# A change to a kernel

A Trainium2 kernel in raw Bass. Each change is traced through the code before it is run; then its result is given, and at the end why.

## The inputs

From the reference program:

~~~python
D_MODEL = 1024
BATCH = 1
SEQ = 512
DEPTH = 1
HEAD_DIM = 64
SWA_Q_HEADS = 8
SWA_KV_HEADS = 2
SWA_WINDOW = 128
FOX_HEADS = 8
BLOCK = 128
ROPE_THETA = 10000.0
N_EXPERTS = 32
TOP_K = 4
D_FF_EXPERT = D_MODEL
SWIGLU_LIMIT = 7.0
SWIGLU_ALPHA = 1.702
EPS = 1e-6
NEG = -1e30
ATTN_SCALE = HEAD_DIM ** -0.5
SWA_Q_W = SWA_Q_HEADS * HEAD_DIM
SWA_KV_W = SWA_KV_HEADS * HEAD_DIM
FOX_W = FOX_HEADS * HEAD_DIM
IN_SPLITS = (SWA_Q_W, SWA_KV_W, SWA_KV_W, FOX_W, FOX_W, FOX_W, FOX_HEADS, 2 * D_MODEL)
IN_W = SWA_Q_W + 2 * SWA_KV_W + 3 * FOX_W + FOX_HEADS + 2 * D_MODEL
kernel_name = "hybrid_swa_sink_fox_moe_block"
_drawn_inputs = setup_inputs
def setup_inputs(seed: int = 0) -> dict:
    key = jax.random.key(seed)
    ks = jax.random.split(key, 24)
    f32 = jnp.float32
    def nrm(k, shape, scale):
        return jax.random.normal(k, shape, f32) * scale
    L = DEPTH
    return {
        "x": nrm(ks[0], (BATCH, SEQ, D_MODEL), 1.0),
        "positions": (jnp.arange(SEQ, dtype=jnp.int32)[None, :]
                      + jax.random.randint(ks[1], (BATCH, 1), 0, 4096, dtype=jnp.int32)),
        "norm1_g": 1.0 + nrm(ks[2], (L, D_MODEL), 0.02),
        "w_in": nrm(ks[3], (L, D_MODEL, IN_W), D_MODEL ** -0.5),
        "b_forget": 3.0 + nrm(ks[4], (L, FOX_HEADS), 0.5),
        "b_gate": nrm(ks[5], (L, 2 * D_MODEL), 0.02),
        "q_norm_swa": 1.0 + nrm(ks[6], (L, HEAD_DIM), 0.02),
        "k_norm_swa": 1.0 + nrm(ks[7], (L, HEAD_DIM), 0.02),
        "sinks": nrm(ks[8], (L, SWA_Q_HEADS), 0.5),
        "q_norm_fox": 1.0 + nrm(ks[9], (L, HEAD_DIM), 0.02),
        "k_norm_fox": 1.0 + nrm(ks[10], (L, HEAD_DIM), 0.02),
        "w_o_swa": nrm(ks[11], (L, SWA_Q_W, D_MODEL), SWA_Q_W ** -0.5),
        "w_o_fox": nrm(ks[12], (L, FOX_W, D_MODEL), FOX_W ** -0.5),
        "w_out": nrm(ks[13], (L, D_MODEL, D_MODEL), D_MODEL ** -0.5),
        "norm2_g": 1.0 + nrm(ks[14], (L, D_MODEL), 0.02),
        "w_router": nrm(ks[15], (L, D_MODEL, N_EXPERTS), D_MODEL ** -0.5),
        "b_router": nrm(ks[16], (L, N_EXPERTS), 0.01),
        "w_gate_up": nrm(ks[17], (L, N_EXPERTS, D_MODEL, 2 * D_FF_EXPERT), D_MODEL ** -0.5),
        "b_gate_up": nrm(ks[18], (L, N_EXPERTS, 2 * D_FF_EXPERT), 0.01),
        "w_down": nrm(ks[19], (L, N_EXPERTS, D_FF_EXPERT, D_MODEL), D_FF_EXPERT ** -0.5),
        "b_down": nrm(ks[20], (L, N_EXPERTS, D_MODEL), 0.01),
    }
def setup_inputs(seed=0):
    import zlib
    import numpy as np
    out = dict(_drawn_inputs(seed))
    spreads = {}
    factors = {'b_gate': 4.408,
     'q_norm_swa': 3.457,
     'k_norm_swa': 3.969,
     'sinks': 31.057,
     'k_norm_fox': 3.563,
     'b_gate_up': 8.0,
     'b_down': 8.0}
    for name, (base, spread) in spreads.items():
        noise = np.random.default_rng([zlib.crc32(name.encode()), seed]).standard_normal(out[name].shape)
        drawn = base * np.exp(spread * noise) if base else spread * noise
        out[name] = __import__('jax').numpy.asarray(drawn.astype(out[name].dtype))
    for name, factor in factors.items():
        out[name] = (out[name] * factor).astype(out[name].dtype)
    return out
~~~

## The kernel

This version passes the check below. Parts that the changes do not touch are left out, as marked.

~~~python
from contextlib import ExitStack
import numpy as np
import concourse.bass as bass
from concourse import mybir
F32 = mybir.dt.float32
F32R = mybir.dt.float32r
BF16 = mybir.dt.bfloat16
I32 = mybir.dt.int32
ALU = mybir.AluOpType
ACT = mybir.ActivationFunctionType
AX = mybir.AxisListType
P = 128
HD = 64
ROPE_THETA = 10000.0
TOP_K = 4
LIMIT = 7.0
ALPHA = 1.702
EPS = 1e-6
NEG = -1e30
SCALE = HD ** -0.5
GW = 256
GROUP = 32
N_GROUPS = 3
SLOTS = GROUP * N_GROUPS
MAGIC = 12582912.0
TWO_PI = 2.0 * np.pi
# ... lines 27 to 29 left out
def bc(ap, axis, n):
    new = ap.unsqueeze(axis)
    shape = list(new.shape)
    shape[axis] = n
    return new.broadcast_to(shape)
def hybrid_block(nc, x, positions, norm1_g, w_in, b_forget, b_gate, q_norm_swa, k_norm_swa, sinks,
                 q_norm_fox, k_norm_fox, w_o_swa, w_o_fox, w_out, norm2_g, w_router, b_router,
                 w_gate_up, b_gate_up, w_down, b_down, out):
    T, D = x.shape[1:]
    NB, KD = T // P, D // P
    HF = b_forget.shape[1]
    HQ = sinks.shape[1]
    QW, FW = HQ * HD, HF * HD
    KV = (w_in.shape[2] - QW - 3 * FW - HF - 2 * D) // (2 * HD)
    KVW = KV * HD
    QKV = QW + 2 * KVW + 3 * FW
    E, F = w_gate_up.shape[1], w_down.shape[2]
    F2 = 2 * F
    assert (NB, KD, HQ, HF, KV, E, F, QKV) == (4, 8, 8, 8, 2, 32, 1024, 2304)
    KA, VA, QF = QW, QW + KVW, QW + 2 * KVW
    KF, VF = QF + FW, QF + 2 * FW
    FL, GATE = QKV, QKV + HF
    SWA_H, FOX_H = HQ + KV, 2 * HF
    N_QKV, N_GATE, N_O, N_OUT = QKV // GW, 2 * D // GW, D // GW, D // GW
    N_WIDE = N_QKV // 2
    QKV_OUT = N_WIDE + N_QKV % 2
    KH = KD // 2
    G_GATE, G_O = N_QKV, N_QKV + N_GATE
    G_OUT = G_O + N_O
    G_END = G_OUT + N_OUT
    SMALL, N_SMALL = 2 * GROUP, E // 2
    MAX_EXTRA = T * TOP_K // SMALL - 1
    LEVELS = -(-T // SMALL) - 1
    ITEMS = 2 * E + 2
    PAIRS = E // 2 - 1
    MAX_PAIRS = PAIRS + -(-MAX_EXTRA // 2)
# ... lines 66 to 70 left out
    with ExitStack() as ctx:
# ... lines 72 to 75 left out
            def __init__(self, size):
                self.start, self.end = Region.top, Region.top + size
                self.at = self.start
                Region.top = self.end
                assert self.end <= nc.sbuf_usable_end, (self.end, nc.sbuf_usable_end)
            def rewind(self, offset=0):
                self.at = self.start + offset
            def put(self, name, shape, dt=F32):
                size = int(np.prod(shape[1:])) * (2 if dt == BF16 else 4)
                t = nc.alloc_sbuf_tensor_at(name, shape, dt, offset=self.at)
                Region.offset[name] = self.at
                self.at += (size + 31) // 32 * 32
                assert self.at <= self.end, (name, self.at - self.end)
                return t
        def in_place_of(old, name, shape, dt=F32):
            return nc.alloc_sbuf_tensor_at(name, shape, dt, offset=Region.offset[old])
        K = 1024
# ... lines 93 to 168 left out
        HN = SWA_H + FOX_H
# ... lines 170 to 277 left out
        ps = ctx.enter_context(nc.psum_tensor("ps", [P, 8, 512], F32))
# ... lines 279 to 283 left out
        h2_dram = nc.dram_tensor("h2_dram", (T, D), F32, kind="Internal").ap()
# ... lines 285 to 293 left out
        def sem(name):
            return ctx.enter_context(nc.semaphore(name))
# ... lines 296 to 344 left out
        def groups(i):
            return N_GROUPS - i % 2
        def groups_before(i):
            return 3 * i - i // 2
        def lists_before(i):
            return 2 * i - i // 2
        def bigs_before(i):
            return i - i // 2
        def counted(per_pair, at, pair):
            return at if pair is None else pair * per_pair + at
        def gu_chunk(k):
            return gu_head[:, k, :] if k < 6 else gu_tail[:, k - 6, :]
        def dn_chunk(i, j):
            return (dn_odd0, dn_odd1)[j][:, :] if i % 2 else dn_even[:, j, :]
        def every_second(t):
            return slice(t // 2 * 2 * P + t % 2, (t // 2 + 1) * 2 * P, 2)
        def every_fourth(t):
            return slice(t // 4 * 4 * P + t % 4, (t // 4 + 1) * 4 * P, 4)
        units = [(c, b, h) for c in reversed(range(NB)) for b in (0, 1) for h in range(8)]
        NU = len(units)
        NP = NU // 2
        QKT = [(s, j) for s in range(4) for j in range((HQ // 2, KV, HF // 2, HF // 2)[s])]
        QKT_BANK = (4, 5, 2, 3)
        def turned(s, j):
            bank = ps[:, QKT_BANK[QKT.index((s, j)) % 4], :]
            return (qaT, kaT, qfT, kfT)[s][:, j, :], bank, (1.0, 1.0, g_fx[:, 0:1], g_fx[:, 1:2])[s]
        def width(n):
            c, fox, _ = units[n]
            return (c + 1) * P if fox else min(c + 1, 2) * P
        block = ctx.enter_context(nc.Block())
        @block.sync
        def _(sp):
# ... lines 377 to 412 left out
            def load_gu(e, q):
                src = w_gu_v[e, q] if isinstance(e, int) else w_gu_v[bass.ds(e, 1), q].rearrange("a p n -> (a p) n")
                two = gu_head[:, 2 * q:2 * q + 2, :] if q < 3 else gu_tail[:, :, :]
                sp.dma_start(two.rearrange("p a n -> p (a n)"), src).then_inc(gu_in[q], 16)
            def load_dn(e, i, j):
                src = w_dn_v[e, j] if isinstance(e, int) else w_dn_v[bass.ds(e, 1), j].rearrange("a p n -> (a p) n")
                sp.dma_start(dn_chunk(i, j), src).then_inc(dn_in[i % 2][j], 16)
# ... lines 420 to 438 left out
            def gu_free(q, i, pair=None):
                if q < KD // 2 - 1:
                    sp.wait_ge(gu_used[q], counted(2, i, pair))
                else:
                    sp.wait_ge(bank_done, counted(5, groups_before(i), pair))
# ... lines 444 to 446 left out
            sp.wait_ge(items_ready, 1)
            n_pairs = sp.value_load(pairs[0:1, 0:1], min_val=PAIRS, max_val=MAX_PAIRS)
            with sp.Fori(0, n_pairs) as pair:
                for i in (2, 3):
                    e = sp.value_load(experts[0:1, bass.ds(pair * 2 + i, 1)], min_val=0, max_val=E - 1)
# ... lines 452 to 458 left out
        def _(pool):
            steps = [0]
            def then(ins):
                steps[0] += 1
                ins.then_inc(pool_step, 1)
                pool.wait_ge(pool_step, steps[0])
# ... lines 465 to 520 left out
            def gather(small):
                g.indirect_dma_start(out=xg_a[:, :], out_offset=None, in_=h2_rows[:, :],
                                     in_offset=bass.IndirectOffsetOnAxis(ap=idx_g[:, 0:1], axis=0)).then_inc(xg_in, 16)
                if not small:
                    g.indirect_dma_start(out=xg_b[:, :], out_offset=None, in_=h2_rows[:, :],
                                         in_offset=bass.IndirectOffsetOnAxis(ap=idx_g[0:HD, 1:2], axis=0)).then_inc(xg_in, 16)
            def add_rows(i, pair=None):
                small = i % 2
                col = slice(i, i + 1) if pair is None else bass.ds(pair * 2 + i, 1)
                pool.wait_ge(consts, 1)
                pool.wait_ge(ya_ready, counted(2, i + 2, pair))
                if not small:
                    pool.wait_ge(yb_ready, counted(1, bigs_before(i) + 2, pair))
                n = 1 if small else 2
# ... lines 535 to 538 left out
                g.indirect_dma_start(out=out_rows[:, :],
                                     out_offset=bass.IndirectOffsetOnAxis(ap=idx_s[:, 0:1], axis=0),
                                     in_=y_a[:, :], in_offset=None, compute_op=ALU.add).then_inc(added, 16)
                if not small:
                    g.indirect_dma_start(out=out_rows[:, :],
                                         out_offset=bass.IndirectOffsetOnAxis(ap=idx_s[0:HD, 1:2], axis=0),
# ... lines 545 to 559 left out
            pool.wait_ge(items_ready, 1)
            n_pairs = pool.value_load(pairs[0:1, 0:1], min_val=PAIRS, max_val=MAX_PAIRS)
            with pool.Fori(0, n_pairs) as pair:
                for i in (1, 2):
                    pool.wait_ge(idx_ready, pair * 2 + (i + 3))
# ... lines 565 to 567 left out
                    add_rows(i - 1, pair)
            add_rows(0, n_pairs)
            add_rows(1, n_pairs)
        @block.scalar
        def _(act):
# ... lines 573 to 581 left out
            def split_high(g):
                act.wait_ge(stage_in[g % 2], stage_waits[g])
                if g >= 2:
                    act.wait_ge(group_done, g - 1)
                sc.copy(st_h[:, g % 2], st_w[:, g % 2]).then_inc(split_hi, 1)
# ... lines 587 to 643 left out
            def keep_even_turned(m):
                act.wait_ge(pT_ps, m + 1)
                if m >= 2:
                    act.wait_ge(pv_done, m - 1)
                sc.copy(pT_sb[:, 0, 0:width(m)], ps[:, 4, 0:width(m)]).then_inc(pT_even, 1)
            for n in range(NU):
                if n >= 2 and n % 2 == 0:
                    keep_even_turned(n - 2)
                act.wait_ge(shift, n // 2 + 1)
# ... lines 653 to 671 left out
            def keep_odd(k):
                act.wait_ge(h2T_ps, k + 1)
                sc.activation(h2T[:, k, :], ps[:, 5, :], ACT.Identity,
                              scale=vcol[:, 8 + k:9 + k]).then_inc(h2T_out[1], 1)
# ... lines 676 to 685 left out
            keep_odd(KD - 1)
            act.wait_ge(rstd_ready, 2)
            for c in range(NB):
                sc.activation(h2n[:, c, :], x_tok[:, c, :], ACT.Identity, scale=rstd[:, 1, c:c + 1]).then_inc(h2_ready, 1)
                if c == 1:
                    act.wait_ge(r_shifted, 1)
                    sc.activation(r_ex[:, :, :], r_ex[:, :, :], ACT.Exp).then_inc(r_exp, 1)
            act.wait_ge(gateT_ps, 1)
            sc.copy(gateT[:, :], ps[:, 5, 0:P]).then_inc(gateT_ready, 1)
            def keep_rows(i, pair=None):
                if i > 0:
                    act.wait_ge(gu_turned, counted(5, groups_before(i), pair))
                for n in range(groups(i)):
                    act.wait_ge(bank_done, counted(5, groups_before(i) + n + 1, pair))
                    sc.copy(gu_tok[:, n, :], ps[:, n, :]).then_inc(rows_kept, 1)
            def sigmoid(i, pair=None):
                s = slice(0, groups(i) * GROUP)
                act.wait_ge(g_ready, counted(2, i + 1, pair))
                if i > 0:
                    act.wait_ge(gs_ready, counted(2, i, pair))
                sc.activation(act_s[:, :, s], act_g[:, :, s], ACT.Sigmoid, scale=ALPHA).then_inc(sig_ready, 1)
            def weigh(i, pair=None):
                col = slice(i, i + 1) if pair is None else bass.ds(pair * 2 + i, 1)
                act.wait_ge(consts, 1)
                act.wait_ge(dn_used[1], counted(2, i + 1, pair))
                act.wait_ge(y_free, counted(2, i + 1, pair))
                if i % 2 == 0:
                    sc.activation(y_odd[:, :], ps[HD:P, 5, :], ACT.Identity,
                                  scale=gate_all[HD:P, col, 1:2].rearrange("p a n -> p (a n)")).then_inc(y_odd_ready, 1)
                sc.activation(y_a[:, :], ps[:, 4, :], ACT.Identity,
                              scale=gate_all[:, col, 0:1].rearrange("p a n -> p (a n)")).then_inc(ya_ready, 1)
            for c in range(NB):
                act.wait_ge(bdn_out, 2 * c + 2)
                act.dma_start(out[0, c * P:(c + 1) * P, :], x_tok[:, c, :]).then_inc(acc_set[c], 16)
            keep_rows(0)
            sigmoid(0)
            act.sem_inc(ya_ready, 1)
            act.wait_ge(items_ready, 1)
            n_pairs = act.value_load(pairs[0:1, 0:1], min_val=PAIRS, max_val=MAX_PAIRS)
            keep_rows(1)
            sigmoid(1)
            weigh(0)
            with act.Fori(0, n_pairs) as pair:
                for i in (2, 3):
                    keep_rows(i, pair)
                    sigmoid(i, pair)
                    weigh(i - 1, pair)
            weigh(1, n_pairs)
        @block.vector
        def _(dve):
            v = nc.vector
            steps = [0]
            def then(ins):
                steps[0] += 1
                ins.then_inc(dve_step, 1)
                dve.wait_ge(dve_step, steps[0])
            def split_low(g):
                dve.wait_ge(split_hi, g + 1)
                v.tensor_tensor(st_l[:, g % 2], st_w[:, g % 2], st_h[:, g % 2].bitcast(F32),
                                ALU.subtract).then_inc(split_lo, 1)
            dve.wait_ge(squared, NB)
            v.tensor_scalar(ssq[:, 0, :], ssq[:, 0, :], 1.0 / D, EPS, ALU.mult, ALU.add).then_inc(var_ready, 1)
            dve.wait_ge(rows_ps, 1)
            v.tensor_copy(vcol[:, :], ps[:, 6, 0:32]).then_inc(vcol_ready, 1)
            dve.wait_ge(rstd_ready, 1)
            for c in range(NB):
                v.tensor_scalar(hn_tok[:, c, :], x_tok[:, c, :], rstd[:, 0, c:c + 1], None, ALU.mult).then_inc(hn_ready, 1)
            split_low(0)
            dve.wait_ge(vcol_ready, 1)
            for k in range(KD):
                dve.wait_ge(hT_hi, k + 1)
                v.scalar_tensor_tensor(out=hT_l[:, k, :], in0=ps[:, k % 4, :], scalar=vcol[:, k:k + 1],
                                       in1=hT_h[:, k, :].bitcast(F32), op0=ALU.mult,
                                       op1=ALU.subtract).then_inc(hT_ready, 1)
            split_low(1)
            dve.wait_ge(wfl_hi, 1)
            v.tensor_tensor(wfl_hl[:, :, 32:64], wfl[:, :, :], wfl_hl[:, :, 0:32].bitcast(F32),
                            ALU.subtract).then_inc(wfl_ready, 1)
            dve.wait_ge(rows_ps, 2)
            v.tensor_copy(bgu[:, :, :].rearrange("p e j -> p j e"),
                          ps[:, 7, :].rearrange("p (j e) -> p j e", e=E)).then_inc(bgu_ready, 1)
            dve.wait_ge(consts, 1)
            v.tensor_reduce(eyes[:, :], ident[:, :].rearrange("p (a e) -> p e a", e=E), AX.X, ALU.add)
            row = tok_f[:, 0:1]
            for n in range(3):
                ins = v.tensor_scalar(above[:, n:n + 1], row, float(GROUP * (n + 1)), None, ALU.is_ge)
            then(ins)
# ... lines 773 to 864 left out
            def finish_block(u):
                c, b, _ = units[8 * u]
                dve.wait_ge(probs, 8 * u + 8)
                sums = den[:, 8 * u:8 * u + 8]
                if b == 0:
                    dve.wait_ge(snk_exp, u // 2 + 1)
                    then(v.tensor_tensor(sums, sums, snk[:, :], ALU.add))
                then(v.reciprocal(rden[:, 8 * u:8 * u + 8], sums))
                dve.wait_ge(pv_done, 8 * u + 8)
                v.tensor_tensor(o_tok[:, c, b * QW:(b + 1) * QW].rearrange("p (h d) -> p h d", d=HD),
                                ps[:, 6 + b, :].rearrange("p (h d) -> p h d", d=HD),
                                bc(rden[:, 8 * u:8 * u + 8], 2, HD), ALU.mult).then_inc(o_out, 1)
            for p in range(NP + 3):
                if p < NP:
# ... lines 879 to 887 left out
                    else:
                        v.tensor_scalar(nb[:, two], mx[:, two], -SCALE, None, ALU.mult).then_inc(shift, 1)
                    if b == 0 and h == 6:
                        dve.wait_ge(shift, p + 1)
                        v.tensor_tensor(snk[:, :], sink_bc[:, :], nb[:, n - 6:n + 2], ALU.add).then_inc(snk_in, 1)
                if 1 <= p <= NP:
# ... lines 894 to 897 left out
                    v.tensor_copy(pT_sb[:, 1, 0:width(m)], ps[:, 5, 0:width(m)]).then_inc(pT_odd, 1)
                if p >= 6 and (p - 6) % 4 == 0:
                    finish_block((p - 6) // 4)
            for k in range(KD):
# ... lines 902 to 904 left out
            def merge_low(j):
                dve.wait_ge(m_hi, j + 1)
                v.tensor_tensor(mT_l[:, j, :], merge_s[:, j % 2, :], mT_h[:, j, :].bitcast(F32),
                                ALU.subtract).then_inc(m_ready, 1)
# ... lines 909 to 928 left out
            def keep_even(k):
                dve.wait_ge(h2T_ps, k + 1)
                v.tensor_scalar(h2T[:, k, :], ps[:, 4, :], vcol[:, 8 + k:9 + k], None, ALU.mult).then_inc(h2T_out[0], 1)
# ... lines 932 to 982 left out
            def item(i, pair):
                return slice(i, i + 1) if pair is None else bass.ds(pair * 2 + i, 1)
            def choose(i, e, pair=None):
                n = 1 if i % 2 else 2
                for c in range(NB):
                    ins = v.tensor_scalar(sel[:, c, 0:n], slot_of[:, 0:n, :], first_place[:, item(i, pair)],
                                          slot_tab[:, c, e], ALU.add, ALU.is_equal)
                ins.then_inc(sel_ready, 1)
            def pick(i, e, pair=None):
                dve.wait_ge(list_ps, counted(2, i, pair))
                v.tensor_copy(row_now[:, :, :], row_tab[:, :, bass.ds(e, 1), :].rearrange("p c a t -> p c (a t)"))
                choose(i, bass.ds(e, 1), pair)
            def keep_gates(i, pair=None):
                n = 1 if i % 2 else 2
                own_gates = gate_all[:, item(i, pair), 0:n].rearrange("p a n -> p (a n)")
                then_gates(v.tensor_reduce(own_gates, list_v[:, 0:n, 2:5], AX.X, ALU.add), i, 1, pair)
                then_gates(v.scalar_tensor_tensor(out=own_gates, in0=place_of[:, 0:n], scalar=low_place[:, item(i, pair)],
                                                  in1=own_gates, op0=ALU.is_ge, op1=ALU.mult), i, 2, pair)
                v.scalar_tensor_tensor(out=own_gates, in0=place_of[:, 0:n], scalar=end_place[:, item(i, pair)],
                                       in1=own_gates, op0=ALU.is_lt, op1=ALU.mult)
            def then_gates(ins, i, step, pair):
                ins.then_inc(gates_step, 1)
                dve.wait_ge(gates_step, counted(4, 2 * i + step, pair))
            def index(i, pair=None):
                n = 1 if i % 2 else 2
                dve.wait_ge(list_ps, counted(2, i + 1, pair))
                if i > 0:
                    dve.wait_ge(xg_in, counted(48, 16 * lists_before(i), pair))
                v.tensor_reduce(row_f[:, 0:n], list_v[:, 0:n, 0:2], AX.X, ALU.add).then_inc(row_sum, 1)
                dve.wait_ge(row_sum, counted(2, i + 1, pair))
                v.tensor_scalar(idx_g[:, 0:n], row_f[:, 0:n], in_row[:, :], None, ALU.add)
                v.tensor_scalar(idx_all[:, item(i, pair), 0:n].rearrange("p a n -> p (a n)"), row_f[:, 0:n], in_row[:, :], None,
                                ALU.add).then_inc(idx_ready, 1)
            def move_rows(i, pair=None):
                dve.wait_ge(xT_ps, counted(2, i + 1, pair))
                ins = v.tensor_tensor(xT[:, :, 0:2 * GROUP], xT_a, bc(g2_near[:, :], 2, 2 * GROUP), ALU.mult)
                if i % 2 == 0:
                    ins = v.tensor_tensor(xT[:, :, 2 * GROUP:], xT_b, bc(g2_near[:, :], 2, GROUP), ALU.mult)
                ins.then_inc(xT_ready, 1)
            def activate(i, e, pair=None):
                at = bgu[:, e, :] if isinstance(e, int) else bgu[:, bass.ds(e, 1), :].rearrange("p a j -> p (a j)")
                rows = slice(0, groups(i) * GROUP)
                if i > 0:
                    dve.wait_ge(a_ready, counted(2, i, pair))
                for n in range(groups(i)):
                    s = slice(n * GROUP, (n + 1) * GROUP)
                    halves = ps[:, n, :].rearrange("p (a k s) -> p a k s", a=2, s=GROUP)
                    dve.wait_ge(gu_turned, counted(5, groups_before(i) + n + 1, pair))
                    v.tensor_tensor(act_g[:, :, s], halves[:, 0], bc(at[:, 0:KD], 2, GROUP), ALU.add)
                    ins = v.tensor_tensor(act_u[:, :, s], halves[:, 1], bc(at[:, KD:2 * KD], 2, GROUP), ALU.add)
                ins.then_inc(gu_out, 1)
                dve.wait_ge(gu_out, counted(2, i + 1, pair))
                v.tensor_scalar(act_g[:, :, rows], act_g[:, :, rows], LIMIT, None, ALU.min).then_inc(g_ready, 1)
                v.tensor_scalar(act_u[:, :, rows], act_u[:, :, rows], LIMIT, -LIMIT, ALU.min, ALU.max).then_inc(u_ready, 1)
                dve.wait_ge(sig_ready, counted(2, i + 1, pair))
                v.tensor_tensor(act_g[:, :, rows], act_g[:, :, rows], act_s[:, :, rows], ALU.mult).then_inc(gs_ready, 1)
                dve.wait_ge(gs_ready, counted(2, i + 1, pair))
                dve.wait_ge(u_ready, counted(2, i + 1, pair))
                if i > 0:
                    dve.wait_ge(dn_used[1], counted(2, i, pair))
                v.scalar_tensor_tensor(out=aT[:, :, rows], in0=act_u[:, :, rows], scalar=1.0, in1=act_g[:, :, rows],
                                       op0=ALU.add, op1=ALU.mult).then_inc(a_ready, 1)
            def weigh_odd(i, pair=None):
                col = slice(i, i + 1) if pair is None else bass.ds(pair * 2 + i, 1)
                dve.wait_ge(y_odd_ready, counted(1, bigs_before(i) + 1, pair))
                v.scalar_tensor_tensor(out=y_b[:, :], in0=ps[0:HD, 5, :],
                                       scalar=gate_all[0:HD, col, 1:2].rearrange("p a n -> p (a n)"),
                                       in1=y_odd[:, :], op0=ALU.mult, op1=ALU.add).then_inc(yb_ready, 1)
            def add_bias(c):
                for m in (2 * c, 2 * c + 1):
                    n0 = m % 2 * 512
                    dve.wait_ge(bdn_ps, m + 1)
                    v.tensor_tensor(x_tok[:, c, n0:n0 + 512], x_tok[:, c, n0:n0 + 512], ps[:, 4 + m % 2, :],
                                    ALU.add).then_inc(bdn_out, 1)
# ... lines 1057 to 1106 left out
            then(v.tensor_scalar(x_past[:, :], x_expert[:, :], E - 0.5, 2.0 * T, ALU.is_ge, ALU.mult))
            then(v.tensor_tensor(x_low[:, :], x_low[:, :], x_past[:, :], ALU.max))
            v.tensor_scalar(x_expert[:, :], x_expert[:, :], E - 1.0, None, ALU.min).then_inc(extra_ready, 1)
            index(1)
            keep_gates(1)
            add_bias(1)
            dve.wait_ge(extra_ps_done, 1)
            v.memset(experts[:, 2 * E:ITEMS], 0)
            v.tensor_copy(experts[:, E:2 * E], extra_ps[0:1, 0, :])
            v.tensor_copy(first_place[:, E:2 * E], extra_ps[:, 1, :])
            v.tensor_copy(low_place[:, E:2 * E], extra_ps[:, 2, :])
            v.tensor_scalar(end_place[:, E:2 * E], extra_ps[:, 2, :], float(SMALL), None, ALU.add)
            then(v.tensor_scalar(past[:, :], iota_f[0:1, 0:E:2], ext_in[0:1, E - 1:E], None, ALU.is_lt))
            then(v.tensor_reduce(pairs_f[:, :], past[:, :], AX.X, ALU.add))
            v.tensor_scalar(pairs[:, :], pairs_f[:, :], float(PAIRS), None, ALU.add).then_inc(items_ready, 1)
            dve.wait_ge(items_ready, 1)
            e = dve.value_load(experts[0:1, 2:3], min_val=0, max_val=E - 1)
            pick(2, e)
            add_bias(2)
            add_bias(3)
            dve.wait_ge(bdn_out, 8)
            v.memset(need[:, 0:1], 0.0).then_inc(yb_ready, 1)
            index(2)
            keep_gates(2)
            move_rows(1)
            activate(0, 0)
            n_pairs = dve.value_load(pairs[0:1, 0:1], min_val=PAIRS, max_val=MAX_PAIRS)
            with dve.Fori(0, n_pairs) as pair:
                for i in (1, 2):
                    e = dve.value_load(experts[0:1, bass.ds(pair * 2 + i, 1)], min_val=0, max_val=E - 1)
                    later = dve.value_load(experts[0:1, bass.ds(pair * 2 + (i + 2), 1)], min_val=0, max_val=E - 1)
                    pick(i + 2, later, pair)
                    index(i + 2, pair)
                    keep_gates(i + 2, pair)
                    move_rows(i + 1, pair)
                    activate(i, e, pair)
                    if i == 1:
                        weigh_odd(0, pair)
            e = dve.value_load(experts[0:1, bass.ds(n_pairs * 2 + 1, 1)], min_val=0, max_val=E - 1)
            activate(1, e, n_pairs)
            weigh_odd(0, n_pairs)
        @block.tensor
        def _(pe):
            pe.wait_ge(ident_done, 1)
            pe.wait_ge(rows_in, 64)
            pe.transpose(ps[:, 6, 0:32], vec_rows[:, :], ident[0:32, 0:32]).then_inc(rows_ps, 1)
            for j in range(2 * KD):
                ins = pe.transpose(ps[:, 7, j * E:(j + 1) * E], bgu_rows[:, every_fourth(j)], ident[0:E, 0:E])
            ins.then_inc(rows_ps, 1)
            for k in range(KD):
                if k >= 4:
                    pe.wait_ge(hT_ready, k - 3)
                for c in range(NB):
                    if k == 0:
                        pe.wait_ge(hn_ready, c + 1)
                    ins = pe.transpose(ps[:, k % 4, c * P:(c + 1) * P], hn_tok[:, c, k * P:(k + 1) * P], ident[:, :])
                ins.then_inc(hT_ps, 1)
            def rows_times_group(dst, xh, xl, wh, wl, waits):
                n = xh.shape[1]
                for k in range(n):
                    if waits:
                        pe.wait_ge(m_ready, k + 1)
                    pe.matmul(dst, xh[:, k], wh[:, k], start=(k == 0), stop=False)
                    pe.matmul(dst, xh[:, k], wl[:, k], start=False, stop=False)
                    ins = pe.matmul(dst, xl[:, k], wh[:, k], start=False, stop=(k == n - 1))
                return ins
            def group_times_rows(dst, wh, wl, xh, xl):
                n = wh.shape[1]
                for k in range(n):
                    pe.matmul(dst, wh[:, k], xh[:, k], start=(k == 0), stop=False)
                    pe.matmul(dst, wh[:, k], xl[:, k], start=False, stop=False)
                    ins = pe.matmul(dst, wl[:, k], xh[:, k], start=False, stop=(k == n - 1))
                return ins
            def token_group(bank, buffer, xh, xl, waits=False):
                for c in range(NB):
                    dst = ps[:, bank + c // 2, c % 2 * GW:(c % 2 + 1) * GW]
                    s = slice(c * P, (c + 1) * P)
                    ins = rows_times_group(dst, xh[:, :, s], xl[:, :, s], st_h[:, buffer], st_l[:, buffer],
                                           waits and c == 0)
                ins.then_inc(group_done, 1)
            def wide_half(w, half):
                k0 = half * KH
                for c in range(NB):
                    dst, rows = ps[:, (1 - w % 2) * NB + c, :], slice(c * P, (c + 1) * P)
                    for k in range(KH):
                        if w == 0 and c == 0:
                            pe.wait_ge(hT_ready, k0 + k + 1)
                        if w == 0 and c == NB - 1 and half == 0 and k == 0:
                            pe.wait_ge(bgu_ready, 1)
                        pe.matmul(dst, hT_h[:, k0 + k, rows], st_h_wide[half][:, k], start=(half == 0 and k == 0), stop=False)
                        pe.matmul(dst, hT_h[:, k0 + k, rows], st_l_wide[half][:, k], start=False, stop=False)
                        ins = pe.matmul(dst, hT_l[:, k0 + k, rows], st_h_wide[half][:, k], start=False,
                                        stop=(half == 1 and k == KH - 1))
                ins.then_inc(group_done, 1)
            for w in range(N_WIDE):
# ... lines 1202 to 1220 left out
            def gate_group(b):
                for d in (0, 1):
                    s = slice(d * P, (d + 1) * P)
                    ins = group_times_rows(ps[:, 2 * b + d, :], st_h[:, b, :, s], st_l[:, b, :, s], hT_h, hT_l)
                ins.then_inc(group_done, 1)
# ... lines 1226 to 1251 left out
            def pair_scores(p):
# ... lines 1253 to 1267 left out
                for at in range(0, w, piece):
                    end = min(at + piece, w)
                    for a in (0, 1):
                        rows = slice(a * HD, (a + 1) * HD)
                        q = (qfT if fox else qaT)[rows, h // 2, c * P:(c + 1) * P]
                        kv = kfT[rows, h // 2, k0 + at:k0 + end] if fox else kaT[rows, h // (HQ // KV), k0 + at:k0 + end]
                        ins = pe.matmul(ps[:, (n + a) % 4, at:end], q, kv, start=False, stop=(not fox and end == w))
                if fox:
                    for a in (0, 1):
                        ins = pe.matmul(ps[:, (n + a) % 4, w - P:w], ident_b[:, :], mask_b[:, 1, :], start=False, stop=True)
                ins.then_inc(scores, 1)
            def unit_transposes(n):
                pe.wait_ge(probs, n + 1)
                if n >= 2:
                    pe.wait_ge((pT_even, pT_odd)[n % 2], n // 2)
                for kb in range(width(n) // P):
                    ins = pe.transpose(ps[:, 4 + n % 2, kb * P:(kb + 1) * P], p_sb[:, n % 4, kb * P:(kb + 1) * P], ident[:, :])
                ins.then_inc(pT_ps, 1)
            def unit_values(n):
                c, fox, h = units[n]
                u, nk = n // 8, width(n) // P
                pe.wait_ge((pT_even, pT_odd)[n % 2], n // 2 + 1)
                if n % 8 == 0 and u >= 2:
                    pe.wait_ge(o_out, u - 1)
                v0 = VF + h * HD if fox else VA + h // (HQ // KV) * HD
                for kb in range(nk):
                    ins = pe.matmul(ps[:, 6 + fox, h * HD:(h + 1) * HD], pT_sb[:, n % 2, kb * P:(kb + 1) * P],
                                    tok[:, c + 1 - nk + kb, v0:v0 + HD], start=(kb == 0), stop=(kb == nk - 1))
                ins.then_inc(pv_done, 1)
# ... lines 1297 to 1316 left out
            for g in range(G_O, G_OUT):
# ... lines 1318 to 1320 left out
                for d in (0, 1):
                    s = slice(d * P, (d + 1) * P)
                    for branch in (0, 1):
                        kk = slice(4 * branch, 4 * branch + 4)
                        if g == G_O and d == 0:
                            pe.wait_ge(oT_ready, 4 * branch + 4)
                        ins = group_times_rows(ps[:, (g - G_O) % 2 * 4 + 2 * d + branch, :], st_h[:, g % 2, kk, s],
                                               st_l[:, g % 2, kk, s], oT_h[:, kk], oT_l[:, kk])
                    ins.then_inc(group_done if d else half_done, 1)
            def turn_x1(m):
                pe.wait_ge(x1_ready, m + 1)
                for k in (2 * m, 2 * m + 1):
                    if k >= 2:
                        pe.wait_ge(h2T_out[k % 2], k // 2)
                    for c in range(NB):
                        ins = pe.transpose(ps[:, 4 + k % 2, c * P:(c + 1) * P], x_tok[:, c, k * P:(k + 1) * P], ident[:, :])
                    ins.then_inc(h2T_ps, 1)
            def route(m):
                for half in (0, 1):
                    pe.wait_ge(h2T_out[half], m + 1)
                if m % 2 == 0:
                    return
                for k in range(2 * m - 2, 2 * m + 2):
                    rows = slice(k % 4 * E, (k % 4 + 1) * E)
                    ins = pe.matmul(ps[rows, 6, :], w_rt[:, k, :], h2T[:, k, :], start=(m == 1), stop=(m == N_OUT - 1))
                if m == N_OUT - 1:
                    ins.then_inc(lgT_ps, 1)
# ... lines 1348 to 1364 left out
            def keep_warm(n):
                for _ in range(n):
                    pe.matmul(ps[:, 2, :], ones_b[:, :], warm_b[:, :], start=True, stop=True)
# ... lines 1368 to 1375 left out
                dst = ps[:, 6, c * E:(c + 1) * E]
                for c1 in range(c + 1):
                    pe.matmul(dst, (before_b if c1 == c else ones_b)[:, :], sign_b[:, c1, :], start=(c1 == 0), stop=False)
                for c1 in range(NB):
                    ins = pe.matmul(dst, minus_b[:, :], sel_b[:, c1, :], start=False, stop=(c1 == NB - 1))
            ins.then_inc(place_ps, 1)
            for c in range(NB):
                pe.matmul(ps[:, 4, 0:E], ones_b[:, :], sel_b[:, c, :], start=(c == 0), stop=(c == NB - 1))
            for c in range(NB):
                ins = pe.matmul(cnt_col, sel_b[:, c, :], ones_b[:, 0:1], start=(c == 0), stop=(c == NB - 1))
            ins.then_inc(cnt_ps, 1)
            def lists(i, pair=None):
                pe.wait_ge(sel_ready, counted(2, i + 1, pair))
                if i > 0:
                    pe.wait_ge(idx_ready, counted(2, i, pair))
                for a in (0,) if i % 2 else (0, 1):
                    for c in range(NB):
                        ins = pe.matmul(list_v[:, a, :], sel[:, c, a, :], row_now[:, c, :], start=(c == 0), stop=(c == NB - 1))
                ins.then_inc(list_ps, 1)
            def turn_rows(i, pair=None):
                pe.wait_ge(xg_in, counted(48, 16 * lists_before(i + 1), pair))
                if i > 0:
                    pe.wait_ge(xT_ready, counted(2, i, pair))
                by_half_a = ps[:, 6, :].rearrange("p (h c g s) -> p c g h s", h=2, c=4, g=2)
                by_half_b = ps[:, 7, 0:256].rearrange("p (h c s) -> p c h s", h=2, c=4)
                for c in range(4):
                    ins = pe.transpose(by_half_a[:, c], xg_a[:, every_second(c)], ident[:, :])
                if i % 2 == 0:
                    for c in range(4):
                        ins = pe.transpose(by_half_b[:, c], xg_b[:, every_second(c)], ident[0:HD, 0:HD])
                ins.then_inc(xT_ps, 1)
            def bias_rows(c):
                pe.wait_ge(gateT_ready, 1)
                pe.wait_ge(b_dn_in, 2 * 16 * NB)
                for m in (2 * c, 2 * c + 1):
                    if m >= 2:
                        pe.wait_ge(bdn_out, m - 1)
                    pe.matmul(ps[:, 4 + m % 2, :], gateT[c * E:(c + 1) * E, :],
                              b_dn[m % 2][c * E:(c + 1) * E, :], start=True, stop=True).then_inc(bdn_ps, 1)
            def gate_up(i, pair=None):
                pe.wait_ge(xT_ready, counted(2, i + 1, pair))
                if i > 0:
                    pe.wait_ge(gu_out, counted(2, i, pair))
                for k in range(KD):
                    if k % 2 == 0:
                        pe.wait_ge(gu_in[k // 2], counted(32, i * 16 + 16, pair))
                    for n in range(groups(i)):
                        for j in range(4):
                            ins = pe.matmul(ps[j * GROUP:(j + 1) * GROUP, n, :], xT[:, k, n * GROUP:(n + 1) * GROUP],
                                            gu_chunk(k)[:, j * 512:(j + 1) * 512], start=(k == 0), stop=(k == KD - 1))
                        if k == KD - 1:
                            ins.then_inc(bank_done, 1)
                    if k % 2 and k < KD - 1:
                        ins.then_inc(gu_used[k // 2], 1)
                    if i == 0 and k == 1:
                        lists(1)
                    if i == 0 and k in (2, 4, 5):
                        bias_rows((k + 1) // 2)
                    if i == 0 and k == 3:
                        extras()
            def extras():
                pe.wait_ge(extra_ready, 1)
                pe.wait_ge(gates_step, 3)
                for a, col in enumerate((x_expert, x_first, x_low)):
                    ins = pe.matmul(extra_ps[:, a, :], col[:, :].broadcast_to([E, P]), eyes[0:E, :], start=True, stop=True)
                ins.then_inc(extra_ps_done, 1)
            def turn_gate_up(i, pair=None):
                for n in range(groups(i)):
                    pe.wait_ge(rows_kept, counted(5, groups_before(i) + n + 1, pair))
                    out_v = ps[:, n, :].rearrange("p (j c s) -> p c j s", j=4, c=4)
                    for c in range(4):
                        ins = pe.transpose(out_v[:, c], gu_tok[:, n, every_fourth(c)], ident[:, :])
                    ins.then_inc(gu_turned, 1)
            def down(i, pair=None):
                pe.wait_ge(a_ready, counted(2, i + 1, pair))
                pe.wait_ge(yb_ready, counted(1, bigs_before(i) + 1, pair))
                pe.wait_ge(ya_ready, counted(2, i + 1, pair))
                for j in (0, 1):
                    pe.wait_ge(dn_in[i % 2][j], counted(16, i // 2 * 16 + 16, pair))
                    for k in range(4):
                        for u in range(4):
                            ins = pe.matmul(ps[u * GROUP:(u + 1) * GROUP, 4, :],
                                            aT[:, 4 * j + k, u // 2 * GROUP:(u // 2 + 1) * GROUP],
                                            dn_chunk(i, j)[:, k * D + u % 2 * 512:k * D + (u % 2 + 1) * 512],
                                            start=(j == 0 and k == 0), stop=(j == 1 and k == 3))
                    if i % 2 == 0:
                        for k in (0, 2):
                            for u in range(4):
                                ku = k + u // 2
                                ins = pe.matmul(ps[u * GROUP:(u + 1) * GROUP, 5, :], aT[:, 4 * j + ku, 2 * GROUP:],
                                                dn_chunk(i, j)[:, ku * D + u % 2 * 512:ku * D + (u % 2 + 1) * 512],
                                                start=(j == 0 and k == 0), stop=(j == 1 and k == 2))
                    ins.then_inc(dn_used[j], 1)
            keep_warm(7)
            pe.wait_ge(sel_ready, 1)
            for a in (0, 1):
                for c in range(NB):
                    ins = pe.matmul(list_v[:, a, 0:2], sel[:, c, a, :], row_tab[:, c, 0, 0:2], start=(c == 0), stop=(c == NB - 1))
            ins.then_inc(list_ps, 1)
            pe.wait_ge(gates_ready, 1)
            pe.transpose(ps[:, 5, 0:P], r_gt[:, :, :].rearrange("p c e -> p (c e)"), ident[:, :]).then_inc(gateT_ps, 1)
            keep_warm(4)
            pe.wait_ge(ranked, 1)
            pe.matmul(order_row, tok_f[0:E, 0:1], at_place[:, :], start=True, stop=True)
            pe.matmul(big_ps, big_col[:, :].broadcast_to([E, P]), eyes[0:E, :], start=True, stop=True).then_inc(order_ps, 1)
            keep_warm(4)
            pe.wait_ge(rows0_ready, 1)
            pe.wait_ge(idx_ready, 1)
            for a in (0, 1):
                for c in range(NB):
                    ins = pe.matmul(list_v[:, a, 2:5], sel[:, c, a, :], row_tab[:, c, 0, 2:5], start=(c == 0), stop=(c == NB - 1))
            ins.then_inc(gates0_ps, 1)
            bias_rows(0)
            keep_warm(6)
            turn_rows(0)
            keep_warm(6)
            gate_up(0)
            lists(2)
            turn_rows(1)
            turn_gate_up(0)
            pe.wait_ge(items_ready, 1)
            n_pairs = pe.value_load(pairs[0:1, 0:1], min_val=PAIRS, max_val=MAX_PAIRS)
            with pe.Fori(0, n_pairs) as pair:
                for i in (1, 2):
                    gate_up(i, pair)
                    lists(i + 2, pair)
                    turn_rows(i + 1, pair)
                    turn_gate_up(i, pair)
                    down(i - 1, pair)
            gate_up(1, n_pairs)
            turn_gate_up(1, n_pairs)
            down(0, n_pairs)
            down(1, n_pairs)
_INS = ["x", "positions", "norm1_g", "w_in", "b_forget", "b_gate", "q_norm_swa", "k_norm_swa", "sinks",
        "q_norm_fox", "k_norm_fox", "w_o_swa", "w_o_fox", "w_out", "norm2_g", "w_router", "b_router",
        "w_gate_up", "b_gate_up", "w_down", "b_down"]
def kernel(**inputs):
    import numpy as _np
    import concourse.bacc as _bacc
    from concourse.bass_utils import run_bass_kernel_spmd as _run
    nc = _bacc.Bacc("TRN2", target_bir_lowering=False, num_devices=1)
    arrays, args = {}, []
    for name in _INS:
        a = _np.ascontiguousarray(inputs[name])
        arrays[f"in_{name}_dram"] = a
        args.append(nc.dram_tensor(f"in_{name}_dram", a.shape, mybir.dt.from_np(a.dtype), kind="ExternalInput").ap())
    args.append(nc.dram_tensor("out_0_dram", inputs["x"].shape, F32, kind="ExternalOutput").ap())
    hybrid_block(nc, *args)
    r = _run(nc, [arrays], core_ids=[0])
    return r.results[0]["out_0_dram"]
~~~

## The check

Each version is built for the chip and then run in the instruction-level simulator with its race detector on. The run must end, and the outputs must be finite and agree with the reference within bounds. A version can fail by a data race, a semaphore race, a deadlock, NaN or inf, wrong values, a read of memory that it has not written, or a refusal by the build. The simulator fills memory that was never written with NaN and refuses most reads of bytes that still belong to an earlier tile.

## Change 1, to the kernel above

~~~diff
--- before.py
+++ after.py
@@ -722,14 +722,14 @@
             act.sem_inc(ya_ready, 1)
             act.wait_ge(items_ready, 1)
             n_pairs = act.value_load(pairs[0:1, 0:1], min_val=PAIRS, max_val=MAX_PAIRS)
-            keep_rows(1)
-            sigmoid(1)
-            weigh(0)
             with act.Fori(0, n_pairs) as pair:
-                for i in (2, 3):
+                for i in (1, 2):
                     keep_rows(i, pair)
                     sigmoid(i, pair)
                     weigh(i - 1, pair)
+            weigh(0, n_pairs)
+            keep_rows(1, n_pairs)
+            sigmoid(1, n_pairs)
             weigh(1, n_pairs)
         @block.vector
         def _(dve):
@@ -1143,8 +1143,8 @@
                     if i == 1:
                         weigh_odd(0, pair)
             e = dve.value_load(experts[0:1, bass.ds(n_pairs * 2 + 1, 1)], min_val=0, max_val=E - 1)
+            weigh_odd(0, n_pairs)
             activate(1, e, n_pairs)
-            weigh_odd(0, n_pairs)
         @block.tensor
         def _(pe):
             pe.wait_ge(ident_done, 1)
@@ -1412,7 +1412,7 @@
                         pe.wait_ge(bdn_out, m - 1)
                     pe.matmul(ps[:, 4 + m % 2, :], gateT[c * E:(c + 1) * E, :],
                               b_dn[m % 2][c * E:(c + 1) * E, :], start=True, stop=True).then_inc(bdn_ps, 1)
-            def gate_up(i, pair=None):
+            def gate_up(i, pair=None, down_of=None):
                 pe.wait_ge(xT_ready, counted(2, i + 1, pair))
                 if i > 0:
                     pe.wait_ge(gu_out, counted(2, i, pair))
@@ -1427,6 +1427,8 @@
                             ins.then_inc(bank_done, 1)
                     if k % 2 and k < KD - 1:
                         ins.then_inc(gu_used[k // 2], 1)
+                    if down_of is not None and k == 1:
+                        down(down_of, pair, (0,))
                     if i == 0 and k == 1:
                         lists(1)
                     if i == 0 and k in (2, 4, 5):
@@ -1446,11 +1448,11 @@
                     for c in range(4):
                         ins = pe.transpose(out_v[:, c], gu_tok[:, n, every_fourth(c)], ident[:, :])
                     ins.then_inc(gu_turned, 1)
-            def down(i, pair=None):
+            def down(i, pair=None, halves=(0, 1)):
                 pe.wait_ge(a_ready, counted(2, i + 1, pair))
                 pe.wait_ge(yb_ready, counted(1, bigs_before(i) + 1, pair))
                 pe.wait_ge(ya_ready, counted(2, i + 1, pair))
-                for j in (0, 1):
+                for j in halves:
                     pe.wait_ge(dn_in[i % 2][j], counted(16, i // 2 * 16 + 16, pair))
                     for k in range(4):
                         for u in range(4):
@@ -1502,9 +1504,9 @@
                     turn_rows(i + 1, pair)
                     turn_gate_up(i, pair)
                     down(i - 1, pair)
-            gate_up(1, n_pairs)
+            gate_up(1, n_pairs, down_of=0)
             turn_gate_up(1, n_pairs)
-            down(0, n_pairs)
+            down(0, n_pairs, (1,))
             down(1, n_pairs)
 _INS = ["x", "positions", "norm1_g", "w_in", "b_forget", "b_gate", "q_norm_swa", "k_norm_swa", "sinks",
         "q_norm_fox", "k_norm_fox", "w_o_swa", "w_o_fox", "w_out", "norm2_g", "w_router", "b_router",
~~~

### Trace

1. Hunks in order.
 - ACT: `keep_rows(1)`, `sigmoid(1)`, `weigh(0)` before the loop go. The loop runs `i in (1, 2)`. The tail becomes `weigh(0, n_pairs)`, `keep_rows(1, n_pairs)`, `sigmoid(1, n_pairs)`, `weigh(1, n_pairs)`. Touches gu_turned, bank_done, rows_kept, g_ready, gs_ready, sig_ready, dn_used[1], y_free, y_odd_ready, ya_ready; banks 0 to 2, 4, 5.
 - DVE tail: `weigh_odd(0, n_pairs)` moves ahead of `activate(1, e, n_pairs)`. Touches y_odd_ready, yb_ready, bank 5, y_b.
 - PE `gate_up`: new argument `down_of`; at k == 1 it calls `down(down_of, pair, (0,))`. Banks 4 and 5, aT, dn_even, dn_used[0].
 - PE `down`: new argument `halves`, default `(0, 1)`.
 - PE tail: `gate_up(1, n_pairs, down_of=0)`, `turn_gate_up(1, n_pairs)`, `down(0, n_pairs, (1,))`, `down(1, n_pairs)`.

2. Item coverage on ACT. Call the trip count N, at least 15. The first trip (pair 0) does keep_rows 1, sigmoid 1, weigh 0, then keep_rows 2, sigmoid 2, weigh 1. Pair 7 does rows 15 and weigh 14, then rows 16 and weigh 15. The last trip (pair N-1) does rows 2N-1 and weigh 2N-2, then rows 2N and weigh 2N-1. The tail covers weigh 2N, rows 2N+1, sigmoid 2N+1, weigh 2N+1. Each item from 0 to 2N+1 appears once, in order. With i = 1 and pair 0, `counted(5, groups_before(1), pair)` is 3, equal to the old static value. Up to the end of the loop, ACT's order is unchanged.

3. Is the loop on PE still served? In the loop PE runs gate_up(i), lists, turn_rows, turn_gate_up(i), down(i-1), with `down` at its default halves. ACT runs keep_rows(i), sigmoid(i), weigh(i-1). For i = 1, pair 0, turn_gate_up needs rows_kept >= 4 and ACT supplies it in keep_rows(1) before it waits for dn_used[1] >= 1 in weigh(0). The loop therefore proceeds as before on all trips.

4. State when the loops end. rows_kept counts 3 for item 0 and 5 per pair of items (2 + 3), so 5N+3 after item 2N. dn_used[1] has one increment per completed down of items 0 to 2N-1, so 2N. ya_ready is 1 from `act.sem_inc(ya_ready, 1)` plus 2N weighs, so 2N+1. yb_ready is 1 from the memset of `need` plus N, so N+1. a_ready is 2N+1, since `activate(2, e, N-1)` is item 2N.

5. PE tail, first call. `gate_up(1, N, down_of=0)` waits xT_ready >= 2N+2 (move_rows of item 2N+1 is served in DVE's loop by `move_rows(i + 1, pair)` with i = 2: count 2N+2 reached) and gu_out >= 2N+1 (reached by activate of 2N). At k == 1 it enters `down(0, N, (0,))`: a_ready >= 2N+1, yb_ready >= N+1, ya_ready >= 2N+1. All three can be reached by step 4 without any tail work. dn_in[0][0] >= 16N+16 is a load of item 2N; the SP lines 452 to 458 that issue it are left out, but the printed part shows that its loop reaches items 2N and 2N+1.

6. Does opening an accumulation in banks 4 and 5 between k = 1 and k = 2 spoil anything? Gate_up of the odd item writes banks 0 and 1 only, `ps[j * GROUP:(j + 1) * GROUP, n, :]` with n in 0, 1. As the Trainium skill's PSUM page states, a start clears written-bits only in its own 2 KiB bank and the quadrants it writes. So the half sums in banks 4 and 5 stay, and half 1 has start False and accumulates. The transposes of turn_gate_up also write banks 0 and 1. Item 2N-1's bank 4 was read by weigh(2N-1), ordered by ya_ready >= 2N+1; item 2N-2's bank 5 by weigh_odd, ordered by yb_ready >= N+1. No conflict is visible here.

7. The rest of gate_up: it finishes k = 7 and increments bank_done twice, to 5N+5. The gu_in waits concern item 2N+1; its chunks reuse buffers freed by item 2N, which is finished. Nothing holds PE here.

8. PE tail, second call: `turn_gate_up(1, N)`. Its first wait is `pe.wait_ge(rows_kept, counted(5, groups_before(i) + n + 1, pair))` with groups_before(1) = 3, n = 0, giving 5N+4. The semaphore stands at 5N+3 after item 2N. The next increment has to come from ACT's keep_rows of item 2N+1; `then_inc(rows_kept, 1)` appears nowhere else in the printed code.

9. Where is ACT at that time? After the loop its first call is `weigh(0, N)`. It waits `act.wait_ge(dn_used[1], counted(2, i + 1, pair))`, that is 2N+1. By step 4 it stands at 2N. The missing increment is `ins.then_inc(dn_used[j], 1)` with j = 1 for item 2N. Was it perhaps given by the half inside gate_up? That call has halves (0,), so j is 0 only and it raises dn_used[0]. Half 1 is issued by `down(0, n_pairs, (1,))`, after turn_gate_up(1, N) in PE's own stream.

10. Closing the loop: ACT waits for dn_used[1] = 2N+1 before it can reach keep_rows(1, N). PE waits for rows_kept = 5N+4 before it can reach down half 1. Each wait sits ahead of the instruction that would satisfy the other, on in-order streams. Waits are not pulled past one another; the reordering on TensorE stated by the skill concerns weight loads ahead of in-flight matmuls only. The cycle depends on no data: N cancels out.

11. Could another initial increment lift dn_used[1]? In activate, `dve.wait_ge(dn_used[1], counted(2, i, pair))` for i > 0 needs exactly down(i-1), and weigh(0) needs 1, so the count is one per item with no bias. An offset there would already break the order between down and weigh.

12. DVE tail, briefly. `weigh_odd(0, N)` waits y_odd_ready >= N+1, incremented by ACT's weigh(0, N), which is stuck. DVE stands there too, with activate(2N+1) behind it. Pool's `add_rows(0, n_pairs)` waits ya_ready >= 2N+2, also from that weigh; part of add_rows is left out, but the printed wait is enough.

13. Weighing. The early banks, the counts in the loop and the split accumulation hold up. The tail has a certain cycle between ACT and PE on every schedule, and no data race or wrong value is met before it. The forecast is that the run stops with ACT, PE, DVE and Pool waiting in the tail.

Verdict before the run: it deadlocks (chance of passing: 2 in 100).

### Result

The version deadlocked.

~~~text
DeadlockException: Deadlock detected!
simulate(): machine quiescent with 13 timeline(s) still parked — deadlock:
  Core 0: ACT waits for PE, PE waits for ACT.
  The program has branches, so an instruction said to be still to come may never run.
  Core 0: ACT is stuck at I-1443 (EventSemaphore, just before kernel.py:713): dn_used1 (Sem234) is 30 and must be >= 31. PE I-5875 (Matmult, kernel.py:1467) would add 1, but comes 34 instructions after I-5837, where PE is stuck; 1 more instruction would add to it.
  Core 0: PE is stuck at I-5837 (Matmult, kernel.py:1449): rows_kept (Sem225) is 78 and must be >= 79. ACT I-1466 (TensorCopy, kernel.py:700) would add 1, but comes 7 instructions after I-1443, where ACT is stuck; 1 more instruction would add to it.
  Core 0: SP is stuck at I-5927 (EventSemaphore): barrier_Pool_Activation_PE_DVE_SP_release (Sem97) is 0 and must be >= 1. PL I-5930 (EventSemaphore) would add 4, but comes 22 instructions after I-747, where PL is stuck.
  Core 0: PL is stuck at I-747 (RegisterAlu, just before kernel.py:535): ya_ready (Sem236) is 31 and must be >= 32. ACT I-1457 (Activation, kern
~~~

## Trying a fix

Step 10 of the trace found it: with N = 15, ACT's dn_used1 30 against 31 is 2N against 2N+1, and PE's rows_kept 78 against 79 is 5N+3 against 5N+4. Moving PE's second half ahead of turn_gate_up matches ACT's and DVE's new tail order.

~~~diff
--- before.py
+++ after.py
@@ -1506,6 +1506,6 @@
                     down(i - 1, pair)
             gate_up(1, n_pairs, down_of=0)
+            down(0, n_pairs, (1,))
             turn_gate_up(1, n_pairs)
-            down(0, n_pairs, (1,))
             down(1, n_pairs)
 _INS = ["x", "positions", "norm1_g", "w_in", "b_forget", "b_gate", "q_norm_swa", "k_norm_swa", "sinks",
~~~

The half's three waits already hold after gate_up, so it raises dn_used[1] to 31; weigh(0), keep_rows(1), turn_gate_up and activate then follow. Banks 4 and 5 are apart from banks 0 and 1, and down(1) still waits for the weighs. No count or space total changes. The remaining risk is a left-out Pool or SP wait, or a race that the deadlock hid; both look small. Chance of passing: 93 in 100.

The patched version passed the check.

The run confirms that half 1 ahead of `turn_gate_up` breaks the cycle; the patched version was not run on a chip. It cures the fault and keeps the split. "The half's three waits" is short by one: `pe.wait_ge(dn_in[i % 2][j], ...)` waits afresh for half 1's weights. Given up is half 1 behind the odd item's transposes. ACT's order `keep_rows`, `weigh`, `sigmoid` is another place to mend, untried.

## Why change 1 failed

The rule comes from the code and the message: an engine's stream passes no wait before it is met, so an increment behind an unmet wait is not made. Here ACT's and PE's increments each stood behind a wait for the other, so both stopped. Before the change ACT ran the odd item's `keep_rows` and `sigmoid` ahead of the even item's `weigh`, which matched PE's `turn_gate_up` ahead of `down`. A chip would hang too, as both waits are real semaphore waits in in-order streams.

The trace in hindsight. Steps 8 to 10 decided it and hold: they name both waits and the increments behind them, and step 12's Pool wait is in the message too. Step 5 rested on left-out SP lines for the load of item 2N, and step 12 on a partly left-out `add_rows`; neither carries the verdict. Step 7 calls item 2N finished; its `gate_up` and `turn_gate_up` are, while its `down` and `weigh` are still open, and this does not touch the verdict. The patched version keeps the early half of `down`, so step 6's view of banks 4 and 5 is borne out in the simulator for the odd item's matmuls between the halves. Its transposes no longer stand between the halves.

To carry over. When waits or increments move within an engine's stream, write out each engine's stream in order and check that no cycle forms, in which each engine's unmet wait stands ahead of the increment that the next engine in the cycle waits for. Where a producer is split, note which part raises the awaited semaphore.
